# A change to a kernel

A Trainium2 kernel in raw Bass. Each change is traced through the code before it is run; then its result is given, and at the end why.

## The inputs

From the reference program:

~~~python
D_MODEL = 1024
BATCH = 1
SEQ = 512
DEPTH = 1
CHUNK = 64
Q_BLOCK = 128
HEAD_DIM = 64
H_FOX = 8
H_CHK = 8
W_FOX = H_FOX * HEAD_DIM
W_CHK = H_CHK * HEAD_DIM
LEFT_CHUNKS = 8
MAX_REL = 128
N_REL = 2 * MAX_REL + 1
N_BRANCH = 2
D_FF = 4 * D_MODEL
EPS = 1e-6
NEG = -1e30
N_IN = 3 * W_FOX + H_FOX + 3 * W_CHK + N_BRANCH * D_MODEL
SPLITS = tuple(np.cumsum([W_FOX, W_FOX, W_FOX, H_FOX, W_CHK, W_CHK, W_CHK]).tolist())
DEPTH_2 = 2
N_EVEN = (DEPTH_2 + 1) // 2
N_ODD = DEPTH_2 // 2
DN_ALPHA = (2.0 * DEPTH_2) ** 0.25
DN_BETA = (8.0 * DEPTH_2) ** -0.25
LN_EPS = 1e-5
RMS_EPS = 1e-6
GLA_HEADS = 4
GLA_DK = 64
GLA_DV = 128
GLA_GATE_RANK = 16
GLA_TAU = 16.0
GLA_QK = GLA_HEADS * GLA_DK
GLA_V = GLA_HEADS * GLA_DV
GLA_SPLITS = (GLA_QK, GLA_QK, GLA_V, GLA_V, GLA_GATE_RANK)
GLA_IN = sum(GLA_SPLITS)
GLA_OFFSETS = tuple(int(o) for o in np.cumsum(GLA_SPLITS)[:-1])
RW_HEADS = 8
RW_N = 64
RW_W = RW_HEADS * RW_N
RW_DECAY_RANK = 64
RW_A_RANK = 64
RW_GATE_RANK = 160
def setup_inputs(seed=0):
    out = dict(first_inputs(seed))
    for name, value in second_inputs(seed + 1).items():
        if name != "x":
            out[name + "_2"] = value
    return out
def setup_inputs(seed=0):
    import zlib
    import numpy as np
    out = dict(_drawn_inputs(seed))
    spreads = {}
    factors = {'norm1': 7.732,
     'norm2': 3.188,
     'gla_gate_b_2': 7.721,
     'gla_norm_g_2': 8.0,
     'rwkv_w2_2': 2.979,
     'rwkv_a0_2': 8.0,
     'rwkv_k_k_2': 8.0,
     'rwkv_k_a_2': 8.0,
     'rwkv_r_k_2': 3.261,
     'rwkv_ln_g_2': 8.0,
     'rwkv_ln_b_2': 8.0,
     'mla_q_norm_g_2': 8.0,
     'mla_w_q_b_2': 3.131,
     'mla_kv_norm_g_2': 8.0}
    for name, (base, spread) in spreads.items():
        noise = np.random.default_rng([zlib.crc32(name.encode()), seed]).standard_normal(out[name].shape)
        drawn = base * np.exp(spread * noise) if base else spread * noise
        out[name] = __import__('jax').numpy.asarray(drawn.astype(out[name].dtype))
    for name, factor in factors.items():
        out[name] = (out[name] * factor).astype(out[name].dtype)
    return out
~~~

## The kernel

This version passes the check below. Parts that the changes do not touch are left out, as marked.

~~~python
import math
from contextlib import ExitStack
import numpy as np
import concourse.bass as bass
from concourse import mybir
F32 = mybir.dt.float32
F32R = mybir.dt.float32r
BF16 = mybir.dt.bfloat16
I32 = mybir.dt.int32
ACT = mybir.ActivationFunctionType
ALU = mybir.AluOpType
AX = mybir.AxisListType
P = 128
T = 512
D = 1024
KD = D // P
NT = T // P
HD = 64
C32 = 32
NCH = T // C32
# ... lines 21 to 24 left out
DN_ALPHA = 4.0 ** 0.25
# ... lines 26 to 28 left out
    def __init__(self, sem):
        self.sem, self.base = sem, 0
    def at(self, n):
        return self.sem, n + self.base
class Chain:
    def __init__(self, eng, signal, before=0):
        self.eng, self.counter, self.before, self.n = eng, signal, before, 0
# ... lines 36 to 39 left out
class Core:
    def __init__(self, nc, ctx):
        self.nc, self.ctx, self.counters, self.stage_no = nc, ctx, {}, 0
    def sb(self, ctx, name, shape, dtype=F32, side="left"):
        return ctx.enter_context(self.nc.sbuf_tensor(f"{name}_{self.stage_no}", shape, dtype, side=side))
    def alias(self, name, shape, dtype, at):
        return self.nc.alloc_sbuf_tensor_at(f"{name}_{self.stage_no}", shape, dtype, offset=at)
    def ps(self, ctx, name, shape):
        return ctx.enter_context(self.nc.psum_tensor(f"{name}_{self.stage_no}", shape, F32))
    def sig(self, name):
        if name not in self.counters:
            self.counters[name] = Signal(self.ctx.enter_context(self.nc.semaphore(name)))
        return self.counters[name]
# ... lines 53 to 64 left out
def constants(core, A):
    nc, ctx = core.nc, core.ctx
    core.x = core.sb(ctx, "x", [P, KD, T])
    core.ident = core.sb(ctx, "ident", [P, P])
    core.ident16 = core.sb(ctx, "ident16", [P, P], BF16)
    core.ones = core.sb(ctx, "ones", [P, 32])
    core.mean_ones = core.sb(ctx, "mean_ones", [P, P])
    core.head_ones = core.sb(ctx, "head_ones", [P, P])
    core.centre = core.sb(ctx, "centre", [P, P])
    core.head_ident = core.sb(ctx, "head_ident", [P, HD])
    core.causal_mask = core.sb(ctx, "causal_mask", [P, P], BF16)
    core.chunk_mask = core.sb(ctx, "chunk_mask", [P, P], BF16)
    core.tri = core.sb(ctx, "tri", [P, 3, P])
    core.in_chunk = core.sb(ctx, "in_chunk", [P, CPT, HD])
    core.scan_keep = core.sb(ctx, "scan_keep", [P, T])
    core.pick_pair_head = core.sb(ctx, "pick_pair_head", [P, 4, P])
    core.of_own_half = core.sb(ctx, "of_own_half", [P, 2, HD])
# ... lines 82 to 88 left out
    for layer in range(2):
# ... lines 90 to 92 left out
    places, at = [], 0
    for name, src in vectors:
# ... lines 95 to 99 left out
    core.places, core.row_tiles = places, -(-at // P)
    core.vec = core.sb(ctx, "vec", [P, core.row_tiles * P])
    core.v = {name: core.vec[:, at:at + n] for name, _, at, n in places}
# ... lines 103 to 132 left out
    for n, (base, step) in enumerate([(-1, 1), (0, 1), (-1, -1)]):
# ... lines 134 to 137 left out
    for n, src in enumerate((core.tri[:, 0, :], core.tri[:, 2, :])):
        chain.link(e.tensor_tensor(core.of_own_half[:, n, :], src[:, 0:HD], src[:, HD:P], ALU.add))
def activations(core, ctx):
    core.AH = core.sb(ctx, "act_hi", [P, KD, T], F32R)
    core.AL = core.sb(ctx, "act_lo", [P, KD, T], F32R)
class Span:
    def __init__(self, signal, n):
        self.sem, self.before = signal.sem, signal.base
        signal.base += n
    def at(self, n):
        return self.sem, n + self.before
class Part:
    def __init__(self, g, kt, tiles, pieces, width):
        self.g, self.kt, self.tiles, self.pieces, self.width, self.n = g, kt, tiles, pieces, width, kt * tiles * width
        assert self.n <= KD * P
class Weights:
    LOADS = 3
    def __init__(self, core, ctx):
        self.parts, self.arrivals, self.issued = [], [0] * self.LOADS, 0
        self.raw = [core.sb(ctx, f"w32_{n}", [P, KD * P]) for n in range(self.LOADS)]
        self.landed = [core.sig(f"w_landed{n}") for n in range(self.LOADS)]
        self.hi, self.lo, self.used = core.sig("w_hi_ready"), core.sig("w_lo_ready"), core.sig("w_used")
    def add(self, kt, tiles, pieces, width=P):
# ... lines 161 to 169 left out
        for k0, kt, at, width, src in part.pieces:
# ... lines 171 to 182 left out
class Job:
    def __init__(self, weights, name, tiles, kt, pieces, group=1):
        self.name, self.tiles, self.kt, self.group = name, tiles, kt, group
        self.parts = [weights.add(kt, min(group, tiles - u), pieces(u)) for u in range(0, tiles, group)]
    def bind(self, operand, ready, epilogue):
        self.operand, self.ready, self.epilogue = operand, ready, epilogue
# ... lines 189 to 193 left out
        last = u % self.group == self.group - 1 or u == self.tiles - 1
        return self.part(u) if k == self.kt - 1 and last else None
    def factors(self, g, s, k):
        (w_hi, w_lo), at = g.split_of(self.part(s.u)), (s.u % self.group * self.kt + k) * P
        hi, lo = (x[:, s.cols] for x in self.operand(s, k))
        return (w_hi[:, at:at + P], hi), (w_hi[:, at:at + P], lo), (w_lo[:, at:at + P], hi)
class TokenJob(Job):
    def __init__(self, weights, name, kt, pieces, together=1):
        self.name, self.tiles, self.kt, self.group, self.together = name, NT, kt, NT, together
        self.parts = [weights.add(2, 1, pieces(k), T) for k in range(0, kt, 2)]
# ... lines 204 to 207 left out
    def factors(self, g, s, k):
        w_hi, w_lo = (w[:, k % 2 * T:k % 2 * T + T] for w in g.split_of(self.parts[k // 2]))
        hi, lo = (x[:, s.u * P:(s.u + 1) * P] for x in self.operand(s, k))
# ... lines 211 to 214 left out
WHOLE = slice(0, T)
HALVES = (slice(0, T // 2), slice(T // 2, T))
EDGE = 4
class Sub:
    def __init__(self, job, u, cols, group=1):
        self.job, self.u, self.cols, self.group = job, u, cols, group
        self.starts = [job.starts(u, k) if cols.start == 0 else None for k in range(job.kt)]
# ... lines 222 to 228 stand in the diff
        on_boundary(core, ctx, "w_gap", 512)
        self.w_hi = [core.sb(ctx, f"w_hi{r}", [P, KD * P], F32R) for r in range(self.SLOTS)]
        self.w_lo = [core.sb(ctx, f"w_lo{r}", [P, KD * P], F32R) for r in range(self.SLOTS)]
        self.first, self.end = jobs[0].parts[0].g, jobs[-1].parts[-1].g + 1
        self.subs = []
        tiles = [(j, u) for j in jobs for u in range(j.tiles)]
        starts = {j.name: next(n for n, tile in enumerate(tiles) if tile[0] is j) for j in jobs}
        starts["end"] = len(tiles)
        self.edges = {}
        n = 0
        while n < len(tiles):
            behind = next((name for name in norms if starts[name] == n + EDGE), None)
            ahead = next((name for name in norms if starts[name] == n), None)
            if behind or ahead:
                self.edges[behind or ahead, "tail" if behind else "head"] = len(self.subs)
                for h in range(2):
                    for i in range(EDGE):
                        group = 1 if behind else (EDGE, 2)[h] if i == 0 else 0 if i < (EDGE, 2)[h] else 1
                        self.subs.append(Sub(*tiles[n + i], HALVES[h], group))
# ... lines 248 to 254 stand in the diff
        self.bank = bank or [core.ps(ctx, f"acc{r}", [P, T]) for r in range(self.BANKS)]
# ... lines 256 to 262 stand in the diff
            found[s.job, s.u, s.cols.start, s.cols.stop] = s
            s.partner = found.get((s.job, s.u - 1, s.cols.start, s.cols.stop))
# ... lines 265 to 282 left out
    def start_of(self, job):
        return next(s.n for s in self.subs if s.job is job)
    def last_sub(self, job, u):
        return [s for s in self.subs if s.job is job and s.u == u][-1]
# ... lines 287 to 290 left out
    def dve_of(self, s):
        return self.dve.at(s.dves)
    def dve_through(self, e, n):
        if n >= 0 and self.subs[n].dves:
            e.wait_ge(*self.dve.at(self.subs[n].dves))
# ... lines 296 to 304 left out
    def replaced(self):
        parts = self.weights.parts
        return [(p, parts[p.g - self.SLOTS]) for p in parts[self.first + max(self.SLOTS, self.given):self.end]]
    def first_parts(self):
# ... lines 309 to 322 left out
    def multiply(self, e, group, between):
        w = self.weights
        kt = group[0].job.kt
# ... lines 326 to 342 left out
    def run(self, *hooks):
# ... lines 344 to 438 left out
    def __init__(self, dst, func=None, scale=1.0):
        self.dst, self.func, self.scale = dst, func or ACT.Copy, scale
# ... lines 441 to 457 left out
    def __init__(self, dst, share, shift, first=0):
        self.dst, self.share, self.shift, self.shifted = dst, share, shift, shift.shifted
        self.rest = shift.rest[:, first:first + share.shape[1]]
# ... lines 461 to 471 left out
    def __init__(self, core, ctx, shares, shifted):
        self.shares, self.shifted = shares, shifted
        self.rest = core.sb(ctx, "shift_rest", [P, sum(share.shape[1] for share in shares)])
        self.made = Span(core.sig("shift_made"), 1 + len(shares))
    def wait(self, e):
        e.wait_ge(*self.made.at(1 + len(self.shares)))
# ... lines 478 to 487 left out
    def __init__(self, core, alpha=1.0, x_ready=always):
        self.x, self.alpha, self.x_ready = core.x, alpha, x_ready
# ... lines 490 to 499 left out
    def __init__(self, r, y, high, low):
        self.r, self.y, self.high, self.low = r, y, high, low
# ... lines 502 to 521 left out
    def __init__(self, gate, y, high, low):
        self.gate, self.y, self.high, self.low = gate, y, high, low
# ... lines 524 to 548 left out
    def __init__(self, gates, y, high, low, gates_ready):
        self.gates, self.y, self.high, self.low, self.gates_ready = gates, y, high, low, gates_ready
# ... lines 551 to 573 left out
    def __init__(self, core, src, high, low, after=(-1,) * KD):
        self.src, self.high, self.low, self.after = src, high, low, after
        self.hi, self.lo = Span(core.sig("lead_hi"), len(after)), Span(core.sig("lead_lo"), len(after))
    def scalar_after(self, e, n):
        for k, after in enumerate(self.after):
# ... lines 579 to 581 left out
        for k, after in enumerate(self.after):
# ... lines 583 to 586 left out
    def wait(self, e, k):
        e.wait_ge(*self.lo.at(k + 1))
class Through(Hook):
    def __init__(self, core, tile, func, after):
        self.tile, self.func, self.after = tile, func, after
        self.done = Span(core.sig("through"), len(after))
    def scalar_after(self, e, n):
        for k, after in enumerate(self.after):
            if after == n:
                e.activation(self.tile(k), self.tile(k), self.func).then_inc(self.done.sem, 1)
    def wait(self, e):
        e.wait_ge(*self.done.at(len(self.after)))
class Square:
    def __init__(self, k, cols, h, after, before):
        self.k, self.cols, self.h, self.after, self.before = k, cols, h, after, before
class Norm(Hook):
    RING, LATE_SQUARES = T * 4, False
    def __init__(self, core, src, n, squares, high=None, low=None, in_place=True, g=None, b=None, eps=0.0, features=D,
                 spans=HALVES, level=(-1, -1), root=(0, 0), scale=(-1, -1), ready=None, readers=(), lane=0, free=None, free_bank=None):
        self.core, self.src, self.n, self.high, self.low, self.in_place = core, src, n, high, low, in_place
        self.g, self.b, self.eps, self.features, self.spans, self.ready = g, b, eps, features, spans, ready
        self.squares, self.level_after, self.root_before = squares, level, root
        self.scale_after = [[(after, 0, n)] if isinstance(after, int) else after for after in scale]
        self.readers, self.lane, self.free, self.free_bank = readers, lane, free, free_bank
# ... lines 611 to 619 left out
        split, odd = high is not None, n // 2
        self.hi, self.lo = Span(core.sig("norm_hi"), split * H * n), Span(core.sig("norm_lo"), split * H * (n - odd))
        self.lo_pool = Span(core.sig("norm_lo_pool"), split * H * odd)
        place = 0
# ... lines 624 to 641 left out
        bank, at = (self.core.stat_bank[h], T // 2) if self.H == 2 else (self.core.stat_bank[1], 0)
# ... lines 643 to 647 left out
    def out(self, h, k):
        if self.in_place:
            return self.src(k)[:, self.spans[h]]
        return self.core.norm_y[:, (h * self.n + k) % 4, 0:self.width]
# ... lines 652 to 682 left out
    def wait(self, e, s, k):
        for h, reader in enumerate(self.readers):
            if s.n == reader:
                e.wait_ge(*self.lo_at(h, k))
    def level(self, e, h):
        e.wait_ge(*self.summed.at(self.last_of[h] + 1))
        sums, level, at = self.sums_of(h), self.stat_of(h, 0), h * self.quarter
# ... lines 690 to 755 left out
    def __init__(self, core, mean=(0, 0), centre=(-1, -1), **kinds):
        n = KD
        super().__init__(core, lambda k: core.x[:, k, :], n, **kinds)
        self.mean_before, self.centre_after = mean, centre
        self.totals = [EDGE - 1 + EDGE - 1, EDGE - 1 + 2 * (EDGE - 1)]
        self.totalled, self.placed = Span(core.sig("norm_total"), self.totals[1]), Span(core.sig("norm_placed"), 2 * n)
        self.meant, self.centred = Span(core.sig("norm_mean"), 2), Span(core.sig("norm_centred"), 2 * n)
# ... lines 763 to 799 left out
    def wait_placed(self, e):
        e.wait_ge(*self.placed.at(2 * self.n))
# ... lines 802 to 823 left out
def norm_space(core, ctx, layer_norms=True, at=None, bank=None):
# ... lines 825 to 830 left out
    core.norm_squares = buffer("norm_squares", [P, Norm.RING])
    core.norm_stat = buffer("norm_stat", [P, 2, 3, P])
    if layer_norms:
        core.norm_total = buffer("norm_total", [P, T])
    else:
        core.norm_y = buffer("norm_y", [P, 4, T // 2])
    core.stat_bank = bank or [core.ps(ctx, f"norm_bank{n}", [P, T]) for n in range(2)]
def tile_of(x, at=0):
    return lambda k: x[:, at + k, :]
def operand_of(high, low, at=0):
    return lambda s, k: (high[:, at + k, :], low[:, at + k, :])
def behind(core, gemm, name, before, **kinds):
    tail = gemm.edges[name, "tail"]
    head = gemm.edges.get((name, "head"), len(gemm.subs))
# ... lines 845 to 849 left out
def rms_between(core, g, name, before, g_vec, in_place):
    tail, head, a, b, kinds = behind(core, g, name, before, g=g_vec, in_place=in_place, eps=1e-6)
# ... lines 852 to 856 left out
def ln_between(core, g, name, before, layer, half):
    tail, head, a, b, kinds = behind(core, g, name, before, g=core.v[f"ln_g{layer}{half}"],
# ... lines 859 to 864 left out
class Start(Hook):
# ... lines 866 to 885 left out
    def wait(self, e, s, k):
        if s.n == 0:
            e.wait_ge(*self.lo.at(k + 1))
# ... lines 889 to 891 left out
    def sync_first(self, e):
        core, weights = self.core, self.core.weights
# ... lines 894 to 987 left out
    def low(self, e, k):
        e.wait_ge(*self.hi.at(k + 1))
        e.scalar_tensor_tensor(out=self.core.AL[:, k, :], in0=self.bank[k][:, :], scalar=self.g[:, k:k + 1],
                               in1=self.core.AH[:, k, :].bitcast(F32), op0=ALU.mult, op1=ALU.subtract).then_inc(self.lo.sem, 1)
    def scalar_after(self, e, n):
        if n == -1:
# ... lines 994 to 1000 left out
            for k in range(KD):
                e.wait_ge(*self.normed.at(k + 1))
                e.activation(self.core.AH[:, k, :], self.bank[k][:, :], ACT.Identity, scale=self.g[:, k:k + 1])\
                 .then_inc(self.hi.sem, 1)
        if n == 2:
            e.wait_ge(*self.turned_rows.at(1))
            e.activation(self.core.vec[:, :], self.bank[7][:, 0:self.core.row_tiles * P], ACT.Copy).then_inc(self.kept_rows.sem, 1)
    def roots(self, e, t):
# ... lines 1009 to 1011 left out
        e.activation(self.junk[:, :], self.x_tok[:, t, :], ACT.Square, accum_out=self.sums[:, t:t + 1]).then_inc(self.squared.sem, 1)
        e.wait_ge(*self.squared.at(t + 1))
        e.activation(self.root[:, t:t + 1], self.sums[:, t:t + 1], ACT.Sqrt, scale=1.0 / D, bias=self.eps[:, 0:1])\
# ... lines 1015 to 1027 stand in the diff
        self.scored, self.maxed, self.exped, self.inverted, self.scaled, self.turned_p, self.ready_p = (
            Span(core.sig(f"a_{s}"), self.UNITS) for s in units)
# ... lines 1030 to 1036 left out
    def pair_ending(self, m, late):
        r, rest = divmod(m - late - 7, 8)
        return r if rest == 0 and 0 <= r < self.PAIRS else None
    def scores(self, e, n, units):
# ... lines 1041 to 1044 left out
        for m in range(n, n + units):
            head, i, keys = self.unit(m)
            e.matmul(self.score[m % 2][:, 0:keys], self.queries(head)[:, P * i:P * i + P], self.keys(head)[:, 0:keys],
                     start=True, stop=False)
        for m in range(n, n + units):
            head, i, keys = self.unit(m)
            self.bias(e, self.score[m % 2], head, keys).then_inc(self.scored.sem, 1)
# ... lines 1052 to 1060 left out
    def multiply(self, e, n):
        i, r = self.unit(n)[1], n // 8
        e.wait_ge(*self.ready_p.at(n + 1))
        if n % 8 == 1 and r >= 2:
            e.wait_ge(*self.kept.at(r - 1))
        elif n % 8 == 1 and self.before:
            e.wait_ge(*self.before.kept.at(self.before.PAIRS - 1 + r))
# ... lines 1068 to 1071 left out
        last.then_inc(self.multiplied.sem, 1)
# ... lines 1073 to 1083 left out
    def vector(self, e, a, b):
        for m in self.steps_in(a, b):
# ... lines 1086 to 1090 left out
                                negate=True).then_inc(self.maxed.sem, 1)
            if 0 <= m - self.SCALE < self.UNITS:
# ... lines 1093 to 1100 stand in the diff
        e.reciprocal(inverse, self.sums[:, n % 4:n % 4 + 1]).then_inc(self.inverted.sem, 1)
# ... lines 1102 to 1104 left out
    def scalar(self, e, a, b):
        for m in self.steps_in(a, b):
            n = m - self.TURN
            if 0 <= n < self.UNITS:
                width = (self.unit(n)[1] + 1) * P
                e.wait_ge(*self.turned_p.at(n + 1))
                if n >= 3:
                    e.wait_ge(*self.multiplied.at((n - 3) // 2 + 1))
                e.activation(self.probs_T[:, n % 3, 0:width], self.turned[n % 2][:, 0:width], ACT.Copy)\
                 .then_inc(self.ready_p.sem, 1)
            if m < self.UNITS:
                keys = self.unit(m)[2]
                e.wait_ge(*self.maxed.at(m + 1))
                if m >= 3:
                    e.wait_ge(*self.turned_p.at(m - 2))
# ... lines 1120 to 1125 stand in the diff
    else:
        probs, probs_T = (core.alias(name, [P, 3, T], F32, at + n * 3 * T * 4) for n, name in enumerate(("probs", "probs_T")))
# ... lines 1128 to 1133 stand in the diff
        self.H, self.core, self.fa, self.qs, self.ks, self.forget_bias = H, core, fa, qs, ks, forget_bias
        self.bias = core.sb(ctx, "forget_bias", [H, 1])
# ... lines 1136 to 1141 left out
    def place(self, g, n):
        self.g, self.n = g, n
    def wait(self, e):
        e.wait_ge(*self.row.at(16))
        e.wait_ge(*self.ones.at(1))
    def vector_after(self, e, n):
        z, steps = self.z[:, :], self.steps
        if n == self.n:
            e.wait_ge(*self.loaded.at(16))
            e.wait_ge(*self.g.act_of(self.g.subs[n]))
            e.memset(self.one[:, :], 1.0)
            e.tensor_scalar(z, self.fa[0:self.H, :], self.bias[:, 0:1], None, ALU.add).then_inc(steps.sem, 1)
            e.wait_ge(*steps.at(1))
            e.scalar_tensor_tensor(out=self.mag[:, :], in0=z, scalar=-1.0, in1=z, op0=ALU.mult, op1=ALU.max)\
             .then_inc(steps.sem, 1)
        if n == self.n + 2:
            e.wait_ge(*self.exps.at(2))
            e.scalar_tensor_tensor(out=self.log_f[:, :], in0=z, scalar=0.0, in1=self.soft[:, :], op0=ALU.min,
                                   op1=ALU.subtract).then_inc(steps.sem, 1)
            e.wait_ge(*steps.at(3))
            e.tensor_tensor_scan(self.cum[:, :], self.one[:, :], self.log_f[:, :], 0.0, ALU.mult, ALU.add)\
             .then_inc(steps.sem, 1)
            e.wait_ge(*steps.at(4))
            e.tensor_scalar(self.cum[:, :], self.cum[:, :], -1.0, None, ALU.mult).then_inc(steps.sem, 1)
# ... lines 1166 to 1179 left out
class Relative(Hook):
    def __init__(self, core, ctx, rel_bias, scratch, near, window):
        H = 8
        self.H, self.core, self.rel_bias, self.scratch, self.near, self.window = H, core, rel_bias, scratch, near, window
        self.ext, self.far = core.sb(ctx, "rel_extended", [H, EXTENDED]), core.sb(ctx, "rel_far", [P, H])
        self.loaded, self.extended = Span(core.sig("rel_loaded"), 16), Span(core.sig("rel_extended"), 1)
        self.stored, self.windows = Span(core.sig("rel_stored"), 16), Span(core.sig("rel_windows"), 32)
        self.made = Span(core.sig("rel_made"), 2)
    def wait(self, e):
        e.wait_ge(*self.made.at(2))
# ... lines 1190 to 1209 left out
class Rope(Hook):
# ... lines 1211 to 1231 left out
    def wait(self, e, n):
        e.wait_ge(*self.tiles[n][6][2].at(16 * len(self.tiles[n][4])))
# ... lines 1234 to 1240 left out
    def place(self, e, n):
        x, _, _, _, places, _, (_, turned, placed) = self.tiles[n]
        e.wait_ge(*turned.at(3))
        for rows, dst in places:
            e.dma_start(dst, x[rows, :]).then_inc(placed.sem, 16)
# ... lines 1246 to 1261 left out
    def gpsimd(self, e):
        self.place(e, 0)
        self.swap(e, 1)
        x, places, placed = self.again
# ... lines 1266 to 1272 left out
    def vector_after(self, e, n):
        step = n - self.first
# ... lines 1275 to 1322 left out
class RopeLoad(Hook):
    def __init__(self, rope, free):
        self.rope, self.free = rope, free
    def gpsimd(self, e):
        e.wait_ge(*self.free)
        self.rope.load(e)
class RopeFirst(Hook):
    def __init__(self, rope):
        self.rope = rope
    def gpsimd(self, e):
        self.rope.swap(e, 0)
class Results:
    def __init__(self, signal, names):
        self.counter, self.names = signal, list(names)
        self.index = {name: n + 1 for n, name in enumerate(self.names)}
        assert len(self.index) == len(self.names)
        self.marked = 0
# ... lines 1340 to 1343 left out
    def at(self, name, it=0, ahead=0):
        return self.counter.at(it * len(self.names) + (ahead * len(self.names) + self.index[name]))
# ... lines 1346 to 1348 left out
    def __init__(self, signal, names):
        super().__init__(signal, len(names))
        self.index, self.marked = {name: n + 1 for n, name in enumerate(names)}, 0
# ... lines 1352 to 1355 left out
    def of(self, name):
        return self.at(self.index[name])
# ... lines 1358 to 1394 left out
    def ready(self, free, norm, low_rank, keys, values, gates):
        self.free, self.norm, self.low_rank_there, self.keys_there = free, norm, low_rank, keys
        self.values_there, self.gates_there = values, gates
# ... lines 1398 to 1632 left out
    def __init__(self, core, ctx, A, at):
        self.core, self.end = core, at + 3 * T * 4
        self.warm, self.warmed = core.sb(ctx, "rw_warm", [P, 1]), Span(core.sig("rwp_warmed"), 1)
        self.wa, self.g2 = (core.alias(s, [P, T], F32, at + n * T * 4) for n, s in enumerate(("rw_wa", "rw_g2")))
        self.g2_tail = core.alias("rw_g2_tail", [32, T], F32, at + 2 * T * 4)
        self.sources = A["rwkv_w2_2"][0], A["rwkv_a2_2"][0], A["rwkv_g2_2"][0]
        self.loaded = Span(core.sig("rwp_loaded"), 64)
# ... lines 1640 to 2321 left out
    def low(self, e, t):
        cols = slice(t * P, (t + 1) * P)
        e.wait_ge(*self.act.of(f"hi{t}"))
        self.dve.mark(e.tensor_tensor(self.core.AL[:, 4:8, cols], self.o[:, 4:8, cols], self.core.AH[:, 4:8, cols].bitcast(F32),
                                      ALU.subtract), f"lo{t}")
# ... lines 2327 to 2394 left out
    def high(self, e, t):
        cols = slice(t * P, (t + 1) * P)
        e.wait_ge(*self.dve.of(f"out{t}"))
        self.act.mark(e.activation(self.core.AH[:, 4:8, cols], self.o[:, 4:8, cols], ACT.Copy), f"hi{t}")
# ... lines 2399 to 2438 left out
    def __init__(self, states, alpha):
        super().__init__(lambda u: states.early[:, u % 2, :], scale=1.0 / alpha)
        self.states = states
# ... lines 2442 to 2449 left out
def plan(core, A):
    w, jobs = core.weights, core.jobs
# ... lines 2452 to 2483 left out
    odd = A["mla_w_in_2"][0]
# ... lines 2485 to 2516 left out
def first_attentions(core, ctx, A, scratch, o, o_at, wide, wide_at):
# ... lines 2518 to 2556 left out
    def causal(e, s, head, keys):
# ... lines 2558 to 2569 left out
def mix_and_ffn(core, ctx, A, o, o_at, wide, wide_at):
# ... lines 2571 to 2574 left out
    hid_hi, hid_lo = (core.sb(ctx, f"hid_{s}", [P, KD, T], F32R) for s in ("hi", "lo"))
# ... lines 2576 to 2578 left out
    lead = Lead(core, tile_of(o), tile_of(hid_hi), tile_of(hid_lo), [k // 2 - 1 for k in range(KD)])
# ... lines 2580 to 2583 left out
    def hidden_ready(up):
        def ready(e, s, k):
            if s.n == g.start_of(s.job):
                e.wait_ge(*g.dve_of(g.last_sub(up, k)))
        return ready
    def mixed_ready(e, s, k):
        if s.u == 0:
            e.wait_ge(*g.dve_of(g.last_sub(J["branch"], 2 * k + 1)))
    J["last_gates"].bind(act, always, Keep(tile_of(wide, 12), ACT.Sigmoid))
    J["branch"].bind(lambda s, k: (hid_hi[:, 4 * (s.u % 2) + k, :], hid_lo[:, 4 * (s.u % 2) + k, :]), branch_ready,
                     GatedSum(wide, y, tile_of(core.AH), tile_of(core.AL), sigmoids.wait))
    J["mix"].bind(act, mixed_ready, Residual(core))
    for c in range(4):
        J[f"up{c}"].bind(act, lambda e, s, k: norm2.wait(e, s, k), ReluSquared(r, y, tile_of(hid_hi), tile_of(hid_lo)))
# ... lines 2598 to 2603 left out
    def normed(e, s, k):
        final.wait(e, s, k)
# ... lines 2606 to 2621 left out
    core.low_rank.last = len(g.subs) - 1
    core.low_rank.free = gla.dve.of(f"yb{NT - 1}")
# ... lines 2624 to 2638 stand in the diff
            self.names.append(up)
            J[up].bind(act, lambda e, s, k: self.first_norm.wait(e, s, k),
# ... lines 2641 to 2648 left out
            J[down].bind(operand_of(hid_hi, hid_lo), self.hidden_ready(J[up]), Residual(core, 1.0 if c else DN_ALPHA, always if c else self.x_ready))
# ... lines 2650 to 2658 stand in the diff
                e.wait_ge(*self.g.dve_of(self.g.last_sub(up, 2 * k + 1)))
        return ready
    def norms(self, g, behind_ffn):
        J, layer = self.core.jobs, self.layer
        self.g = g
# ... lines 2664 to 2670 stand in the diff
    norm_at = core.wide_at + KD * size
    bank = [core.ps(ctx, f"bank{n}", [P, T]) for n in range(8)]
    norm_space(core, ctx, at=norm_at, bank=bank[6:8])
    hid_at = nc.sbuf_base
# ... lines 2675 to 2681 stand in the diff
    early = core.alias("early", [P, 2, T], F32, tmp_at)
    states = States(core, o, wide[:, 0:4, :], decay, [wide[:, 8:12, :], G_second], [wide[:, 4:8, :], rate], gate, wide[:, 12, :],
# ... lines 2684 to 2687 left out
    values_at = core.wide_at
    v = core.alias("mla_v", [P, NT, 2 * T], F32, values_at)
    k_pe = core.alias("mla_k_pe", [P, T], F32, norm_at + 7 * size)
    qr, swapped = (core.alias(f"mla_{s}", [P, 2, T], F32, act_at + (n * KD + 6) * size) for n, s in
# ... lines 2692 to 2699 stand in the diff
        q_norm.wait(e, s, k)
    for name, epilogue in (("kv", Keep(tile_of(o, 6))), ("k_pe", Keep(lambda u: k_pe)), ("q", Keep(tile_of(o)))):
# ... lines 2702 to 2705 left out
    for quad in range(4):
        J[f"kn{quad}"].bind(operand_of(kv_hi, kv_lo), always, KeepHeads(lambda h, quad=quad: ks[:, quad % 2, h, :]))
        J[f"qr{quad}"].bind(act, q_normed, Keep(lambda u, quad=quad: qr[:, quad % 2, :]))
# ... lines 2709 to 2718 stand in the diff
                   level=(head + 6,), root=(head + 9,), scale=(head + 8,), readers=(v0,),
                   ready=lambda k, h: J["kv"].epilogue.there(g, g.sub_of(J["kv"], k, 1)))
    there = [g.last_sub(J["q"], k).n for k in range(6)]
    q_norm = Norm(core, tile_of(o), 6, [Square(k, WHOLE, 0, there[k], there[k] + 1.5) for k in range(6)],
                  tile_of(core.AH), tile_of(core.AL), g=core.v["q_g"], eps=1e-6, features=MLA_Q, spans=(WHOLE,),
                  level=(v0 - 1,), root=(v0 + 3,), scale=(v0 + 2,), readers=(g.start_of(J["qr0"]),), lane=1,
                  free=kv_norm.summed.at(2), free_bank=kv_norm.inverted.at(1),
                  ready=lambda k, h: J["q"].epilogue.there(g, g.sub_of(J["q"], k, 1)))
    rope = Rope(core, ctx, A, values_at, g.start_of(J["up00"]) + 9)
    last_q = g.last_sub(J["q"], 5)
    rope.add(k_pe[:, :], swapped[:, 1, :], g.act_of(last_q), v0 + 3,
             [(slice(HD, HD + ROPE), ks[HD:HD + ROPE, 0, h, :]) for h in range(4)], scale)
    rope.add_again(k_pe[:, :], [(slice(HD, HD + ROPE), ks[HD:HD + ROPE, 1, h, :]) for h in range(4)])
# ... lines 2732 to 2735 left out
    def ready(e, n):
        if n % 16 == 0:
            e.wait_ge(*g.act_of(g.last_sub(J[f"qn{n // 16}"], 1)))
            if n == 0:
                rope.wait(e, 0)
            elif n == 16:
                rope.wait_again(e)
            rope.wait(e, n // 16 + 1)
    def causal(e, s, head, keys):
# ... lines 2745 to 2747 left out
    places = []
    for quad in range(1, 4):
# ... lines 2750 to 2760 stand in the diff
        left = behind + (i + 0.5) / n * total
# ... lines 2762 to 2767 left out
class TokenResidual(Epilogue):
    ACT_TAKES = (0, 0)
    def __init__(self, token_end, half):
        self.token_end, self.half = token_end, half
    def scalar(self, e, g, s):
        return
    def vector(self, e, g, s):
        x = self.token_end.rows(s.u, self.half)
        e.wait_ge(*g.finished(s))
# ... lines 2777 to 2787 stand in the diff
        self.turned, self.kept = Span(core.sig("end_turned"), 2 * NT), Span(core.sig("end_kept"), 2 * NT)
        self.counted, self.gathered = Span(core.sig("end_counted"), 2 * NT), Span(core.sig("end_gathered"), NT)
# ... lines 2790 to 2802 stand in the diff
        for n in range(2 * NT):
            if a <= self.turn_at + n < b:
                t, half = divmod(n, 2)
                if n == 0:
                    e.wait_ge(*self.g.dve_of(self.g.last_sub(self.before, KD - 1)))
                if n >= 2:
                    e.wait_ge(*self.kept.at(n - 1))
# ... lines 2810 to 2813 left out
    def scalar_after(self, e, m):
        n = m - self.turn_at
        if 0 <= n < 2 * NT:
            e.wait_ge(*self.turned.at(n + 1))
            e.activation(self.rows(*divmod(n, 2)), self.bank[n % 2][:, :], ACT.Copy).then_inc(self.kept.sem, 1)
# ... lines 2819 to 2829 left out
    def count(self, e, t, half):
        e.wait_ge(*self.g.dve_of(self.subs[t][half]))
# ... lines 2832 to 2852 left out
    def sync_last(self, e):
        for t in range(NT):
            for half in range(2):
# ... lines 2856 to 2871 stand in the diff
        wide, wide_at = core.sb(core.free_wide, "wide", [P, 2 * KD, T], side="right"), core.nc.sbuf_top
# ... lines 2873 to 2886 left out
        rwkv_chunks_stage(core, rw, decay, rate, gate, o, 4, [rw[:, 8:12, :], G_second], [rw[:, 4:8, :], rate], at)
# ... lines 2888 to 2898 stand in the diff
        scratch = nc.dram_tensor("rel_scratch", (8, EXTENDED), F32, kind="Internal").ap()
# ... lines 2900 to 2921 left out
~~~

## The check

Each version is built for the chip and then run in the instruction-level simulator with its race detector on. The run must end, and the outputs must be finite and agree with the reference within bounds. A version can fail by a data race, a semaphore race, a deadlock, NaN or inf, wrong values, a read of memory that it has not written, or a refusal by the build. The simulator fills memory that was never written with NaN and refuses most reads of bytes that still belong to an earlier tile.

## Change 1, to the kernel above

~~~diff
--- before.py
+++ after.py
@@ -222,7 +222,8 @@
         self.ends = [job.ends(u, k) if cols.stop == T else None for k in range(job.kt)]
 class Gemm:
     BANKS, FEW = 6, 2
-    def __init__(self, core, ctx, jobs, norms=(), first_parts=9, slots=5, few_banks=None, bank=None, given=0, few_first=None):
+    def __init__(self, core, ctx, jobs, norms=(), first_parts=9, slots=5, few_banks=None, bank=None, given=0, few_first=None,
+                 pair=None):
         self.core, self.ctx, self.weights, self.jobs, self.early = core, ctx, core.weights, jobs, first_parts
         self.given = given
         self.SLOTS = slots
@@ -248,7 +249,7 @@
                 n += EDGE
             else:
                 j, u = tiles[n]
-                together = j.together if isinstance(j, TokenJob) else 1
+                together = j.together if isinstance(j, TokenJob) else 2 if (j, u) == (pair, 0) else 1
                 for i in range(together):
                     self.subs.append(Sub(j, u + i, WHOLE, 0 if i else together))
                 n += together
@@ -256,7 +257,7 @@
         few, before = False, {}
         partial, made, made_act, acts, dves, found = 0, 0, 0, 0, 0, {}
         for n, s in enumerate(self.subs):
-            few = few or s.job is few_banks
+            few = (few or s.job is few_banks) and not (s.job is pair and s.u == 2)
             b = n % (self.FEW if few else States.ROOM if s.job is few_first else self.BANKS)
             s.n, s.acc, s.before = n, self.bank[b][:, s.cols], before.get(b)
             before[b] = s
@@ -1015,13 +1016,14 @@
          .then_inc(self.rooted.sem, 1)
 class PairAttention(Hook):
     SCALE, TURN, VALUES, OUT = 1, 2, 3, 4
-    def __init__(self, core, bank, places, queries, keys, values, out, bias, ready, before=None, apart=False):
+    def __init__(self, core, bank, places, queries, keys, values, out, bias, ready, before=None, apart=False,
+                 split=None):
         self.core, self.UNITS = core, len(places)
         self.PAIRS = self.UNITS // 8
         last, step = places[-1], places[-1] - places[-2]
         self.places = list(places) + [last + step * (n + 1) for n in range(self.OUT + 1)]
         self.queries, self.keys, self.values, self.out, self.bias, self.ready = queries, keys, values, out, bias, ready
-        self.before, self.apart = before, apart
+        self.before, self.apart, self.split = before, apart, split
         self.score, self.turned, self.o_bank = bank[0:2], bank[2:4], bank[4:6]
         self.probs, self.probs_T, self.neg_max, self.sums, self.inverse = core.pair_attention_space
         units = ("scored", "maxed", "exped", "inverted", "scaled", "turned_p", "ready_p")
@@ -1093,8 +1095,13 @@
                 self.scale(e, m - self.SCALE)
             r = self.pair_ending(m, self.OUT)
             if r is not None:
-                e.wait_ge(*self.multiplied.at(4 * (r + 1)))
-                e.tensor_copy(self.out(r), self.o_bank[r % 2][:, :]).then_inc(self.kept.sem, 1)
+                if self.split and r in self.split.DIRECT:
+                    self.split.low_of_bank(e, r, self.o_bank[r % 2])
+                else:
+                    e.wait_ge(*self.multiplied.at(4 * (r + 1)))
+                    e.tensor_copy(self.out(r), self.o_bank[r % 2][:, :]).then_inc(self.kept.sem, 1)
+            if self.split:
+                self.split.vector_step(e, m)
     def scale(self, e, n):
         keys, inverse = self.unit(n)[2], self.inverse[:, n % 4:n % 4 + 1]
         e.wait_ge(*self.exped.at(n + 1))
@@ -1120,6 +1127,12 @@
                 e.activation(self.probs[:, m % 3, 0:keys], self.score[m % 2][:, 0:keys], ACT.Exp,
                              bias=self.neg_max[:, m % 4:m % 4 + 1],
                              accum_out=self.sums[:, m % 4:m % 4 + 1]).then_inc(self.exped.sem, 1)
+            if self.split:
+                r = self.pair_ending(m, self.OUT)
+                if r in self.split.DIRECT:
+                    e.wait_ge(*self.multiplied.at(4 * (r + 1)))
+                    self.split.high_of_bank(e, r, self.o_bank[r % 2])
+                self.split.scalar_step(e, m)
 def pair_attention_space(core, ctx, at=None):
     if at is None:
         probs, probs_T = core.sb(ctx, "probs", [P, 3, T]), core.sb(ctx, "probs_T", [P, 3, T])
@@ -1128,6 +1141,31 @@
     core.pair_attention_space = (probs, probs_T,
                                  core.sb(ctx, "neg_max", [P, 4]), core.sb(ctx, "exp_sums", [P, 4]),
                                  core.sb(ctx, "inverse_sums", [P, 4]))
+class MixSplit:
+    DIRECT = (6, 7)
+    def __init__(self, core, src, high, low, steps, free):
+        self.src, self.high, self.low, self.steps, self.free = src, high, low, steps, free
+        self.hi, self.lo = Span(core.sig("split_hi"), KD), Span(core.sig("split_lo"), KD)
+    def scalar_step(self, e, m):
+        for k, step in enumerate(self.steps):
+            if m == step:
+                if k == 0:
+                    e.wait_ge(*self.free)
+                e.wait_ge(*self.attention.kept.at(k + 1))
+                e.activation(self.high(k), self.src(k), ACT.Copy).then_inc(self.hi.sem, 1)
+    def vector_step(self, e, m):
+        for k, step in enumerate(self.steps):
+            if m == step:
+                e.wait_ge(*self.hi.at(k + 1))
+                e.tensor_tensor(self.low(k), self.src(k), self.high(k).bitcast(F32), ALU.subtract).then_inc(self.lo.sem, 1)
+    def high_of_bank(self, e, r, bank):
+        e.activation(self.high(r), bank[:, :], ACT.Copy).then_inc(self.hi.sem, 1)
+    def low_of_bank(self, e, r, bank):
+        e.wait_ge(*self.hi.at(r + 1))
+        e.tensor_tensor(self.low(r), bank[:, :], self.high(r).bitcast(F32), ALU.subtract).then_inc(self.lo.sem, 1)
+    def ready(self, e, s, k):
+        if s.u == 0:
+            e.wait_ge(*self.lo.at(k + 1))
 class Forget(Hook):
     def __init__(self, core, ctx, fa, scratch_at, forget_bias, qs, ks):
         H = 8
@@ -2624,15 +2662,12 @@
     g.run(lead, sigmoids, norm2, final, shift, gla, core.low_rank)
     core.stage_no += 1
 class SwigluFfn:
-    def __init__(self, core, ctx, layer, o, hid_hi, hid_lo, mixed=None, token_end=None):
+    def __init__(self, core, layer, tmp, hid_hi, hid_lo, mixed, token_end=None):
         J = core.jobs
         self.core, self.layer = core, layer
-        r, y = (core.sb(ctx, f"tmp_{s}", [P, 2, T]) for s in "ry")
+        r, y = tmp
         act = operand_of(core.AH, core.AL)
-        if mixed is None:
-            self.lead = Lead(core, tile_of(o), tile_of(core.AH), tile_of(core.AL))
-            J[f"mix{layer}"].bind(act, self.mix_ready, Residual(core, DN_ALPHA))
-        self.names = mixed or [f"mix{layer}"]
+        self.names = mixed
         self.mix = J[self.names[-1]]
         for c in range(len(CHUNKS)):
             up, down = f"up{layer}{c}", f"down{layer}{c}"
@@ -2650,9 +2685,6 @@
     def x_ready(self, e, s, k):
         if s.u == 0:
             self.first_norm.wait_placed(e)
-    def mix_ready(self, e, s, k):
-        if s.u == 0:
-            self.lead.wait(e, k)
     def hidden_ready(self, up):
         def ready(e, s, k):
             if s.n == self.g.start_of(s.job):
@@ -2664,7 +2696,7 @@
         self.first_norm = ln_between(self.core, g, f"up{layer}0", self.mix, layer, 0)
         if behind_ffn:
             self.second_norm = ln_between(self.core, g, behind_ffn, J[self.names[-1]], layer, 1)
-def even_out_to_mla(core, ctx, A, o):
+def even_out_to_end(core, ctx, A, o, out):
     J, nc, size = core.jobs, core.nc, T * 4
     act_at = nc.sbuf_base
     activations(core, ctx)
@@ -2675,7 +2707,8 @@
     hid_hi, hid_lo = (core.sb(ctx, f"hid_{s}", [P, KD, T], F32R) for s in ("hi", "lo"))
     qs, ks = (core.alias(f"mla_{s}", [P, 2, 4, T], F32, hid_at + n * KD * size) for n, s in enumerate("qk"))
     tmp_at = nc.sbuf_base
-    ffn = SwigluFfn(core, ctx, 0, o, hid_hi, hid_lo, ["mix0a", "mix0b"])
+    tmp = [core.sb(ctx, f"tmp_{s}", [P, 2, T]) for s in "ry"]
+    ffn = SwigluFfn(core, 0, tmp, hid_hi, hid_lo, ["mix0a", "mix0b"])
     wide = core.wide
     assert core.recurrent_at == hid_at
     decay, rate, gate, G_second = core.recurrent
@@ -2692,8 +2725,13 @@
                    enumerate(("qr", "swapped")))
     pair_attention_space(core, ctx, norm_at)
     act = operand_of(core.AH, core.AL)
+    end = TokenEnd(core, ctx, A, out, values_at, norm_at + 4 * size)
+    odd = SwigluFfn(core, 1, tmp, hid_hi, hid_lo, ["mix1"], token_end=end)
     def normed(e, s, k):
         ffn.second_norm.wait(e, s, k)
+    def x_placed(e, s, k):
+        if s.u == 0:
+            ffn.second_norm.wait_placed(e)
     def kv_normed(e, s, k):
         kv_norm.wait(e, s, k)
     def q_normed(e, s, k):
@@ -2709,10 +2747,14 @@
         J[f"qn{quad}"].bind(act, always, KeepHeads(lambda h, quad=quad: qs[:, quad % 2, h, :], scale=scale))
     names = ffn.names + ["kv", "k_pe", "q"]
     names += [f"{s}{quad}" for quad in range(4) for s in (("v",) if quad < 2 else ()) + ("kn", "qr", "qn")]
-    g = Gemm(core, ctx, [J[name] for name in names], norms=("up00", "kv"), few_banks=J["v1"], bank=bank, given=8,
-             few_first=J["mix0a"])
+    split = MixSplit(core, tile_of(o), tile_of(core.AH), tile_of(core.AL), SPLIT_STEPS, core.weights.used.at(J["qn3"].parts[-1].g + 1))
+    J["mix1"].bind(act, split.ready, Residual(core, DN_ALPHA, x_placed))
+    g = Gemm(core, ctx, [J[name] for name in names + odd.names], norms=("up00", "kv", "up10"), few_banks=J["v1"], bank=bank, given=8,
+             few_first=J["mix0a"], pair=J["mix1"])
     states.g = g
     ffn.norms(g, "kv")
+    odd.norms(g, None)
+    end.place(g, core.stat_bank, J["down11"], J["up12"], (J["last0"], J["last1"]), g.dve_of(g.last_sub(J["up10"], 11)))
     head, v0 = g.edges["kv", "head"], g.start_of(J["v0"])
     kv_norm = Norm(core, tile_of(o, 6), 2, [Square(k, WHOLE, 0, head + 4 + k, head + 7) for k in range(2)],
                    tile_of(kv_hi), tile_of(kv_lo), g=core.v["kv_g"], eps=1e-6, features=MLA_KV, spans=(WHOLE,),
@@ -2750,11 +2792,15 @@
         first = g.start_of(J[f"kn{quad}"])
         span = [(first + n, t) for n, t in enumerate((1.4, 1.4, 4.1, 4.1, 4.1))]
         places += places_over(span, 16, 1.4)
-    places += [len(g.subs) + n / 16 for n in range(16)]
+    places += [g.start_of(J["mix1"]) + place for place in MIX_PLACES]
     mla = PairAttention(core, bank[2:8], places, of_quad(qs), of_quad(ks),
-                        lambda kt, head: v[:, kt, HD * head:HD * head + HD], tile_of(o), causal, ready)
-    g.run(states, RopeLoad(rope, states.dve.of("lo3")), ffn.first_norm, ffn.second_norm, kv_norm, RopeFirst(rope), q_norm, rope, mla)
+                        lambda kt, head: v[:, kt, HD * head:HD * head + HD], tile_of(o), causal, ready, split=split)
+    split.attention = mla
+    g.run(states, RopeLoad(rope, states.dve.of("lo3")), ffn.first_norm, ffn.second_norm, kv_norm, RopeFirst(rope), q_norm, rope, mla,
+          odd.first_norm, end)
     core.stage_no += 1
+SPLIT_STEPS = (48, 49, 50, 51, 52, 54)
+MIX_PLACES = [0.1 * n + 0.03 for n in range(16)]
 def places_over(span, n, behind):
     total, found = sum(t for _, t in span) - behind, []
     for i in range(n):
@@ -2777,11 +2823,11 @@
         e.wait_ge(*self.token_end.kept.at(2 * s.u + self.half + 1))
         e.tensor_tensor(x, x, s.acc, ALU.add).then_inc(g.dve.sem, 1)
 class TokenEnd(Hook):
-    def __init__(self, core, ctx, A, out):
+    def __init__(self, core, ctx, A, out, x_at, rows_at):
         self.core, self.out = core, out[0].rearrange("(t p) d -> t p d", p=P)
         self.sources = A["ln_g_2"][1, 1], A["ln_b_2"][1, 1]
-        self.x = core.sb(ctx, "x_tok", [P, NT, D])
-        self.g_rows, self.b_rows = core.sb(ctx, "end_g", [P, D]), core.sb(ctx, "end_b", [P, D])
+        self.x = core.alias("end_x", [P, NT, D], F32, x_at)
+        self.g_rows, self.b_rows = (core.alias(f"end_{s}", [P, D], F32, rows_at + n * D * 4) for n, s in enumerate("gb"))
         self.stats, self.moments = core.sb(ctx, "end_stats", [P, NT, 2, 6]), core.sb(ctx, "end_moments", [P, NT, 2])
         self.level, self.inverse, self.root = (core.sb(ctx, f"end_{s}", [P, NT]) for s in ("level", "inverse", "root"))
         self.loaded, self.stored = Span(core.sig("end_loaded"), 32), Span(core.sig("end_stored"), 16 * 2 * NT)
@@ -2790,13 +2836,14 @@
         self.levelled, self.inverted = Span(core.sig("end_levelled"), NT), Span(core.sig("end_inverted"), NT)
         self.rooted = Span(core.sig("end_rooted"), NT)
         self.centred, self.done = Span(core.sig("end_centred"), 2 * NT), Span(core.sig("end_done"), 2 * NT)
-    def place(self, g, bank, before, beside, last):
-        self.g, self.bank, self.before = g, bank, before
+    def place(self, g, bank, before, beside, last, rows_free):
+        self.g, self.bank, self.before, self.rows_free = g, bank, before, rows_free
         self.turn_at = g.start_of(beside) + 2
         self.subs = [[g.last_sub(job, t) for job in last] for t in range(NT)]
     def rows(self, t, half):
         return self.x[:, t, half * T:(half + 1) * T]
     def gpsimd(self, e):
+        e.wait_ge(*self.rows_free)
         for dst, src in zip((self.g_rows, self.b_rows), self.sources):
             e.dma_start(dst[:, :], src.partition_broadcast(P)).then_inc(self.loaded.sem, 16)
     def tensor(self, e, a, b):
@@ -2856,16 +2903,6 @@
                 e.wait_ge(*self.done.at(2 * t + half + 1))
                 e.dma_start(self.out[t][:, half * T:(half + 1) * T], self.rows(t, half)).then_inc(self.stored.sem, 16)
         e.wait_ge(*self.stored.at(16 * 2 * NT))
-def odd_out(core, ctx, A, o, out):
-    norm_space(core, ctx)
-    hid_hi, hid_lo = (core.sb(ctx, f"hid_{s}", [P, KD, T], F32R) for s in ("hi", "lo"))
-    J, end = core.jobs, TokenEnd(core, ctx, A, out)
-    ffn = SwigluFfn(core, ctx, 1, o, hid_hi, hid_lo, token_end=end)
-    g = Gemm(core, ctx, [J[name] for name in ffn.names], norms=("up10",), first_parts=1)
-    ffn.norms(g, None)
-    end.place(g, core.stat_bank, J["down11"], J["up12"], (J["last0"], J["last1"]))
-    g.run(ffn.lead, ffn.first_norm, end)
-    core.stage_no += 1
 def first_block(core, A, scratch, o, o_at):
     with ExitStack() as c:
         activations(core, c)
@@ -2888,11 +2925,8 @@
 def second_block(core, A, o, out):
     recurrence(core, o)
     with ExitStack() as p:
-        even_out_to_mla(core, p, A, o)
+        even_out_to_end(core, p, A, o, out)
     core.free_wide.close()
-    with ExitStack() as p:
-        activations(core, p)
-        odd_out(core, p, A, o, out)
 def transformer_program(nc, A, out):
     with ExitStack() as ctx:
         core = Core(nc, ctx)
~~~

### Trace

1. The hunks in order.
 - `Gemm` gains `pair`. The first two tiles of that job become one group, and `few` is cleared at tile 2 of it.
 - `PairAttention` gains `split`. For r in 6, 7 the copy to `out(r)` and its `kept` increment are replaced by `high_of_bank`/`low_of_bank`. Step hooks are added on ACT and DVE.
 - `MixSplit` is new: signals `split_hi` and `split_lo`, 8 each; it writes AH and AL.
 - `SwigluFfn` takes `tmp` and drops its `Lead` and `mix_ready`.
 - `even_out_to_end` merges the last stage: one `Gemm` through `last1`, a third norm `up10`, and `TokenEnd` on aliases.
 - The final 16 places move into `mix1`.
 - `TokenEnd` gets `x_at`, `rows_at` and `rows_free`. `odd_out` and its stage go away.

2. Attention step numbers. Three quads give 48 places and `MIX_PLACES` gives 16, so UNITS = 64 and PAIRS = 8. `pair_ending(m, 4)` gives r when m = 11 + 8r: r=0 at 11, r=5 at 51, r=6 at 59, r=7 at 67. Five places are appended with a spacing of 0.1, so step 48 is at mix1+0.03, step 63 at 1.53, step 66 at 1.83, step 67 at 1.93 and step 68 at 2.03.

3. Are the `split` counts met? `SPLIT_STEPS` gives k=0..5 at 48, 49, 50, 51, 52, 54. ACT at step 54 waits `kept.at(6)`, which DVE increments at step 51. ACT at step 52 waits `kept.at(5)`, from step 43. Then k=6 comes at 59 and k=7 at 67, so `hi` rises in k order to 8, and `low_of_bank` waits `hi.at(7)` and `hi.at(8)`. `lo` follows in the same order. The counts agree.

4. `kept` is now incremented six times instead of eight. In `multiply`, `e.wait_ge(*self.kept.at(r - 1))` asks for at most 6, at r=7. Only a later attention would ask for more, and none follows. No printed wait is stranded.

5. Is `o_bank` safe without the copy? r=6 uses bank[6] of the eight and r=7 uses bank[7]. At step 59 ACT waits `multiplied.at(28)`, then reads; DVE waits `hi.at(7)`, then reads the same bank. The two reads are ordered, and PE then writes the other bank. The bank conflict rule of the Trainium skill's PSUM page is therefore respected. The DVE subtraction has one PSUM input and one SBUF input, which is legal.

6. Is a DVE read of `o[k]` after its own copy ordered? The Trainium skill's VectorE page says that queue order does not make this safe. Here the copy raises `kept`, ACT waits `kept.at(k + 1)` and raises `hi`, and DVE waits `hi`. That closes it.

7. Who still reads AH and AL when `MixSplit` writes them? The qr and qn jobs read them as operands; at k=0 ACT waits `weights.used` for the last part of qn3. `qr` aliases AH[6:8] and `swapped` aliases AL[6:8]; those tiles are written at steps 59 and 67. `ready` at n=48 makes PE wait `rope.wait(e, 4 - 0)`, that is `n // 16 + 1`, so quad 3's rope placement has landed before its scores. `multiplied.at(28)` comes after that.

8. Can PE stall on `split.ready` before it issues the attention that feeds it? At k=0 of mix1 tile 0, PE waits `lo.at(1)`. This comes at DVE step 48, behind the ACT exp of unit 48 and so behind the scores of unit 48 at place 0.03. At k=7 it waits `lo.at(8)`, which needs `multiply` of unit 63 at step 66, place 1.83. With a two-tile group over 8 values of k, k=0 covers 0 to 0.25 and k=7 covers 1.75 to 2.0.

9. If the hook for a slice is issued before that slice's matmuls, both are met: 0.03 lies in the first slice and 1.83 in the last (even in the first half of it, 1.75 to 1.875). If it came after, even k=0 would hang. The order stands in left-out lines of `multiply`, so no fault is shown. The values fit the favourable order closely. For k=6, unit 55's product is at place 1.03, before 1.5.

10. The same question on DVE: the residual of mix1 tile 0 must not precede steps at 1.0 to 1.93. The group is marked by `Sub(j, u + i, WHOLE, 0 if i else together)`, as token groups are, and `Hook` calls take ranges a, b. Step 67 at 1.93 is inside a range of two. `run` is left out; nothing printed contradicts it.

11. Banks of mix1. `few` holds for tiles 0 and 1, so they lie in banks 0 and 1, one each since n is consecutive. From tile 2, `n % 6` returns to banks 2 to 5, which held scores and transposes. PE issued tile 0's k=7 after `lo.at(8)`, and that depends on every exp, every transposed copy and both direct reads. Later PE writes are behind those reads. `few` is not set again, as no later job is v1.

12. Do tiles 0 and 1 collide with the edge? `up10`'s tail starts at `starts["up10"] - 4`, mix1 tile 4. Tiles 0 and 1 are grouped, 2 and 3 are single, 4 to 7 are the tail. With `pair=None`, `(j, u) == (pair, 0)` is never true.

13. Norm space. `probs` and `probs_T` cover norm_at up to +6·size, over the squares ring (4·size), the statistics and the first half of the totals. The `up10` norm writes there only from the residual of mix1 tile 1 on, after PE has passed `lo.at(8)` and so has finished reading the probabilities. The statistics banks 6 and 7 were last read by `low_of_bank`, before `lo`.

14. `end_g` and `end_b` take D·4 = 4096 bytes each, norm_at+4·size to +8·size, which ends at the top of `wide`. They overlap the statistics, totals and `k_pe`. The Pool wait `e.wait_ge(*self.rows_free)` is DVE's work on up10 tile 11, beyond the head where the norm is applied; `k_pe`'s copies ended before the attention. The placement lines of the norm are left out. In the hook list the norm precedes `end`, so Pool work of the norm is issued first.

15. `end_x` is 4·1024·4 = 16 KiB at `values_at`, exactly `v`. Its first write comes after `down11`, and `v`'s last reader is unit 63. Its writer is the ACT copy in `scalar_after`, behind `turned`; every byte is written before the token residual reads it, since that waits `kept.at(2 * s.u + self.half + 1)`.

16. Waits that went with removed blocks. The old stage boundary ordered `core.x`; now `x_placed` waits `second_norm.wait_placed` at tile 0. `lead.wait` is replaced by `split.ready`. `qs`/`ks` under `hid` are dead before up10's epilogue, through PE order and `lo.at(8)`. `tmp` is shared by two layers in succession.

17. Space: the stage adds the small `end_*` tiles, about 300 bytes, while the large ones are aliases. The total cannot be formed from the printed lines. PSUM stays at eight banks.

18. Weighing. No printed line shows a fault. The riskiest new access is PE's read of AH[7]/AL[7] in mix1 at k=7, closed by `e.wait_ge(*self.lo.at(k + 1))`, provided the step at 1.83 is issued ahead of it. The remaining risk is a hang from that order, and behind it a race on the aliased norm space. The forecast is a pass.

Verdict before the run: it passes the check (chance of passing: 69 in 100).

### Result

The version deadlocked.

~~~text
DeadlockException: Deadlock detected!
simulate(): machine quiescent with 55 timeline(s) still parked — deadlock:
  core 0 I-11918: parked on SemWait { wait: SyncWait { sync_type: semaphore, id: 104, ant_name: Some("w_lo_ready"), wait_mode: sem_ge_imm, wait_value: Some(234), wait_reg: None }, receive_overhead_ns: 0 }
  core 0 I-12340: parked on SemWait { wait: SyncWait { sync_type: semaphore, id: 167, ant_name: Some("norm_hi"), wait_mode: sem_ge_imm, wait_value: Some(82), wait_reg: None }, receive_overhead_ns: 35 }
  core 0 I-15419: parked on SemWait { wait: SyncWait { sync_type: semaphore, id: 159, ant_name: Some("norm_squared"), wait_mode: sem_ge_imm, wait_value: Some(73), wait_reg: None }, receive_overhead_ns: 29 }
[cut]
~~~

## Trying a fix

The message is cut after three waits. `Span.__init__` reserves counts when it is constructed: `before` is the running base, and the base then grows by `n`. The change calls `odd.norms(g, None)` before `kv_norm` and `q_norm` are built, although its norm runs after both. A two-half layer norm takes 16 counts of `norm_hi`. Four earlier norms likely took 64, so the odd norm holds 65 to 80 and `kv_norm` 81 and 82. At run time `kv_norm` can raise `norm_hi` only to 66, so the wait for 82 never ends. `norm_squared` at 73 is likely the first `kv_norm` square, shifted alike, and `w_lo_ready` at 234 a consequence. A repair must reserve the counts in running order. Moving the one call behind `q_norm` does so for every shared norm signal.

~~~diff
--- before.py
+++ after.py
@@ -2754,5 +2754,4 @@
     states.g = g
     ffn.norms(g, "kv")
-    odd.norms(g, None)
     end.place(g, core.stat_bank, J["down11"], J["up12"], (J["last0"], J["last1"]), g.dve_of(g.last_sub(J["up10"], 11)))
     head, v0 = g.edges["kv", "head"], g.start_of(J["v0"])
@@ -2767,4 +2766,5 @@
                   free=kv_norm.summed.at(2), free_bank=kv_norm.inverted.at(1),
                   ready=lambda k, h: J["q"].epilogue.there(g, g.sub_of(J["q"], k, 1)))
+    odd.norms(g, None)
     rope = Rope(core, ctx, A, values_at, g.start_of(J["up00"]) + 9)
     last_q = g.last_sub(J["q"], 5)
~~~

After the move `kv_norm` reserves `norm_hi` 65 and 66, `q_norm` the next six, and the odd norm follows, as they run. No printed line between the two places needs `odd.first_norm`; the `up10` binding looks it up only when the jobs run. The patch adds no memory or instruction. What the deadlock may have hidden remains: the order of `split.ready` against the attention hooks, and the aliased norm and end rows. A pass is more likely than not. Chance of passing: 80 in 100.

The patched version passed the check.

The pass confirms the diagnosis and closes both hunks, which are one move: with ranges reserved in running order the run ends, and the order feared around `split.ready` did not hang. The patch cures the fault and gives up nothing of the change. The 64 earlier counts, the readings of `norm_squared` and `w_lo_ready`, and so the absolute numbers, were guesses at left-out lines; the patched version was not run on a chip.

## Why change 1 failed

The deciding rule is in `Span.__init__`: `self.before = signal.base`, then `signal.base += n`. A range on a shared signal is numbered by construction, while the semaphore only counts increments. Before the change the two stages kept both orders alike, since `odd_out` built and ran its norm after `even_out_to_mla`. A chip would hang as well (not run): the waits are unsatisfiable, which the Trainium skill's page on debugging hangs lists as a cause.

The trace in hindsight. No step visited `odd.norms(g, None)`. Step 1 noted only "a third norm `up10`", and step 16, on removed blocks, followed waits but not the order of construction. Step 3 recounted `split_hi` and `split_lo`, new signals with one user each, and so never met a shared norm signal. Step 14 relied on the hook list, where "the norm precedes `end`"; that order says nothing about bases.

Assumed unchecked was that a norm's numbers do not depend on where it is built. The printed `Span.__init__`, the line `self.hi, self.lo = Span(core.sig("norm_hi"), split * H * n), ...` and the call standing above `kv_norm = Norm(` show the inversion, so step 18's "No printed line shows a fault" is false.

Step 18's hang was a different one, the issue order inside `mix1`; the patched version keeps those lines and passes, so it is no fault of this check.

To carry over. Where objects reserve ranges of a shared semaphore at construction, compare the order in which they are built with the order in which they increment whenever a change touches either order, as a merge of two stages does.
